# A change to a kernel

A Trainium2 kernel in raw Bass. Each change is traced through the code before it is run; then its result is given, and at the end why.

## The inputs

From the reference program:

~~~python
D_MODEL = 1024
BATCH = 1
SEQ = 1024
DEPTH = 1
GRID_W = 64
CTX_LEN = 256
H_A = 8
KV_A = 2
G_A = H_A // KV_A
DH_A = 64
WINDOW = 128
BLOCK = 128
BAND = BLOCK + 2 * WINDOW
H_B = 8
NOPE_B = 64
ROPE_B = 32
V_B = 64
Q_RANK = 384
KV_RANK = 256
MLA_SCALE = (NOPE_B + ROPE_B) ** -0.5
W_QA = H_A * DH_A
W_KA = KV_A * DH_A
W_VA = KV_A * DH_A
IN_WIDTHS = (W_QA, W_KA, W_VA, Q_RANK, KV_RANK, ROPE_B)
IN_DIM = sum(IN_WIDTHS)
SPLIT_POINTS = tuple(int(v) for v in np.cumsum(IN_WIDTHS)[:-1])
MIX_DIM = H_A * DH_A + H_B * V_B
N_EXPERTS = 16
CAP_FACTOR = 2
D_FF = 512
ROPE_BASE = 10000.0
EPS = 1e-6
CHUNK = 64
GDN_HEADS = 4
GDN_DK = 128
GDN_DV = 128
GDN_CONV = 4
ATT_HEADS = 8
ATT_DH = 64
ATT_BAND = 9
REL_CLIP = 128
D_FF_2 = 2816
FFN_CONV = 3
KEY_A = GDN_HEADS * GDN_DK
VAL_A = GDN_HEADS * GDN_DV
WIDTH_B = ATT_HEADS * ATT_DH
IN_SIZES = (KEY_A, KEY_A, VAL_A, VAL_A, GDN_HEADS, GDN_HEADS,
            WIDTH_B, WIDTH_B, WIDTH_B, D_MODEL, D_MODEL)
D_IN = sum(IN_SIZES)
def setup_inputs(seed=0):
    out = dict(first_inputs(seed))
    for name, value in second_inputs(seed + 1).items():
        if name != "x":
            out[name + "_2"] = value
    return out
def setup_inputs(seed=0):
    import zlib
    import numpy as np
    out = dict(_drawn_inputs(seed))
    spreads = {}
    factors = {'ctx': 2.696,
     'b_mod': 6.66,
     'norm_attn': 8.0,
     'norm_ffn': 6.896,
     'sink': 8.0,
     'q_norm': 8.0,
     'kv_norm': 8.0,
     'w_q_up': 2.856,
     'norm_mix_w_2': 4.714,
     'gdn_norm_w_2': 7.558,
     'norm_ffn_w_2': 13.36,
     'conv_ffn_b_2': 14.256,
     'norm_final_w_2': 7.48,
     'rel_bias_2': 3.419}
    for name, (base, spread) in spreads.items():
        noise = np.random.default_rng([zlib.crc32(name.encode()), seed]).standard_normal(out[name].shape)
        drawn = base * np.exp(spread * noise) if base else spread * noise
        out[name] = __import__('jax').numpy.asarray(drawn.astype(out[name].dtype))
    for name, factor in factors.items():
        out[name] = (out[name] * factor).astype(out[name].dtype)
    return out
~~~

## The kernel

This version passes the check below. Parts that the changes do not touch are left out, as marked.

~~~python
import numpy as np
import concourse.bass as bass
from concourse import mybir
F32 = mybir.dt.float32
BF16 = mybir.dt.bfloat16
U32 = mybir.dt.uint32
I32 = mybir.dt.int32
ALU = mybir.AluOpType
ACT = mybir.ActivationFunctionType
AX = mybir.AxisListType
P = 128
D = 1024
KD = D // P
SEQ, CTX = 1024, 256
NT, NC = SEQ // P, CTX // P
NK = NT + NC
BANK = 512
EPS = 1e-6
NEG = -1e30
# ... lines 20 to 28 left out
GH, GDK = 4, 128
CHUNK = 64
HS, DS = 8, 64
LEAD = 512
FF2 = 2816
NF2 = FF2 // P
class Chain:
    def __init__(self, eng, sem):
        self.eng, self.sem, self.n = eng, sem, 0
# ... lines 38 to 45 left out
class Core:
# ... lines 47 to 52 left out
    def sem(self, name):
        self.mine.append(self.nc.alloc_semaphore(name))
        return self.mine[-1]
    def kept_sem(self, name):
        return self.nc.alloc_semaphore(name)
# ... lines 58 to 61 left out
    def area(self, name, at, *shape, dtype=F32, parts=P):
        n = int(np.prod(shape)) * (2 if dtype == BF16 else 4) // 4
        assert at + n <= self.words, (name, at, n, self.words)
        return self.nc.alloc_sbuf_tensor_at(name, [parts, *shape], dtype, offset=self.base + 4 * at)
    def bank(self, b, n=BANK):
        return self.ps[:, BANK * b:BANK * b + n]
# ... lines 68 to 72 left out
        def _(pe):
            for i, (pieces, target, _, _) in enumerate(groups):
                if i >= 8:
                    pe.wait_ge((by_act, by_dve)[i % 2], (i - 8) // 2 + 1)
                for j, piece in enumerate(pieces):
                    m = target.shape[0]
                    last = nc.tensor.transpose(c.ps[0:m, BANK * (i % 8) + P * j:BANK * (i % 8) + P * j + P],
                                               piece, ident[:, :])
                last.then_inc(tp, 1)
        @block.scalar
        def _(act):
            for i in range(0, len(groups), 2):
                pieces, target, scale, shift = groups[i]
                act.wait_ge(tp, i + 1)
                src = c.ps[0:target.shape[0], BANK * (i % 8):BANK * (i % 8) + P * len(pieces)]
                nc.scalar.activation(target, src, ACT.Identity, scale=1.0 if scale is None else scale,
                                     bias=0.0 if shift is None else shift).then_inc(by_act, 1)
# ... lines 90 to 102 left out
def norm_tokens(c, name, x, xn, n, eps, junk, stat, before=None, arrived=None, turn=1):
# ... lines 104 to 109 left out
        def _(act):
            for t in range(n):
                if arrived is not None:
                    act.wait_ge(arrived[t], 16 * turn)
                if t:
                    act.wait_ge(sq, t)
                nc.scalar.activation(junk[:, :], x[:, t, :], ACT.Square, scale=D ** -0.5,
                                     accum_out=stat[:, 0, t:t + 1]).then_inc(sq, 1)
            act.wait_ge(sq, n)
            nc.scalar.activation(stat[:, 1, 0:n], stat[:, 0, 0:n], ACT.Sqrt, bias=eps[:, 0:1]).then_inc(sd, 1)
        @block.vector
        def _(dve):
            step = Chain(dve, link)
            dve.wait_ge(sd, 1)
            step(nc.vector.reciprocal(stat[:, 2, 0:n], stat[:, 1, 0:n]))
            for t in range(n):
                nc.vector.tensor_scalar(xn[:, t, :], x[:, t, :], stat[:, 2, t:t + 1], None, ALU.mult)
# ... lines 127 to 129 left out
    silu, spread, col, row, read, link = (c.sem(f"mod_{s}") for s in
                                          ("silu", "spread", "columns", "rows", "read", "link"))
    k.tile_in = [c.kept_sem(f"tile_in{t}") for t in range(NK)]
# ... lines 133 to 149 left out
        def _(act):
            act.wait_ge(cin, 16)
            nc.scalar.activation(k.silu_c[:, :, :], k.cond[:, :, :], ACT.Silu).then_inc(silu, 1)
# ... lines 153 to 187 left out
def project_in(c, k, d):
    nc = c.nc
    mm, vec, copied, sq, scaled, sd, rs, link, turn = (c.sem(f"in_{s}") for s in
                                                       ("product", "rotated", "copied", "squares", "scaled", "root", "recip", "banks", "link"))
    SET = 4 * BANK
    with nc.Block(no_gpsimd_drain=True) as block:
# ... lines 194 to 242 left out
        def _(act):
            n_sq = 0
            for t in range(NK):
# ... lines 246 to 257 left out
                for a, n, s in parts:
                    if n_sq:
                        act.wait_ge(sq, n_sq)
                    nc.scalar.activation(k.junk[:, 0:n], raw[:, a:a + n], ACT.Square,
                                         scale=n ** -0.5, accum_out=k.lstat[:, 0, t, s:s + 1]).then_inc(sq, 1)
                    n_sq += 1
                act.wait_ge(sq, n_sq)
                nc.scalar.activation(k.lstat[:, 1, t, 0:len(parts)], k.lstat[:, 0, t, 0:len(parts)], ACT.Sqrt,
                                     bias=k.eps[:, 0:1]).then_inc(sd, 1)
# ... lines 267 to 271 left out
def project_up(c, k, d, which):
    nc = c.nc
    mm, act_done, vec, kr, link = (c.sem(f"up{which}_{s}") for s in ("product", "copied", "rotated", "shared", "link"))
# ... lines 275 to 292 left out
        def _(act):
            for t in range(n):
                act.wait_ge(mm, t + 1)
                base = (t % 4) * 2 * BANK
                if which == "q":
                    nc.scalar.activation(k.b_tok[:, t, :, :], c.ps[:, base:base + 768].rearrange("p (h e) -> p h e", h=HB),
                                         ACT.Identity).then_inc(act_done, 1)
                else:
                    nc.scalar.activation(k.v_b[:, t, :], c.ps[:, base + 512:base + 1024], ACT.Identity).then_inc(act_done, 1)
# ... lines 302 to 328 left out
            def _(pool):
                src = k.kr_key[:, :, :].unsqueeze(2).to_broadcast([P, NK, HB, ROPE])
                for t in range(n):
                    nc.gpsimd.tensor_copy(k.b_tok[:, t, :, NOPE:QKB], src[:, t]).then_inc(kr, 1)
                pool.wait_ge(kr, n)
# ... lines 334 to 336 left out
        self.masks, self.sink, self.bias = masks, sink, bias
        self.tiles = len(values[0])
def attend_pairs(c, k, name, pairs, bufs, bias_in=None, before=None):
    nc = c.nc
    scored, apart, negmax, exped, sunk, turned, out_act, out_dve, rowed, mixed, spread, scaled, link = (
# ... lines 342 to 373 left out
    def product(v):
# ... lines 375 to 382 left out
    with nc.Block(no_gpsimd_drain=True) as block:
# ... lines 384 to 450 left out
        def _(dve):
            step = Chain(dve, link)
            for s in range(-1, n + 1):
                u = s + 1
                if u < n:
# ... lines 456 to 464 left out
                    else:
# ... lines 466 to 470 left out
                        for e in range(2):
                            step.put(nc.vector.tensor_tensor_reduce(out=pre[:, u % 2, e, 0:m], in0=scores(u, e, 0, m), in1=pair.bias[e],
                                                                    scale=1.0, scalar=NEG, op0=ALU.add, op1=ALU.max,
                                                                    accum_out=st[:, 0, e:e + 1]))
# ... lines 475 to 513 left out
def attend_latent(c, k, name, heads, bufs, before=None):
    nc = c.nc
    scored, negmax, exped, turned, out_act, out_dve, rowed, mixed, spread, scaled, link = (
# ... lines 517 to 528 left out
    def product(p):
# ... lines 530 to 543 left out
    with nc.Block(no_gpsimd_drain=True) as block:
# ... lines 545 to 629 left out
        def _(act):
            for s in range(-1, n):
# ... lines 632 to 637 left out
                if u < n:
# ... lines 639 to 642 left out
                    nc.scalar.activation(prob[:, u % 2, :], scores(u), ACT.Exp, bias=st[:, 0, u % 2:u % 2 + 1],
                                         accum_out=st[:, 1, u % 2:u % 2 + 1]).then_inc(exped, 1)
# ... lines 645 to 647 left out
def mix_out(c, k, name, aT, w, w_in_sem, gate, turn, x, out, before=None):
    nc = c.nc
    mm, read, link = (c.sem(f"{name}_{s}") for s in ("product", "read", "link"))
    with nc.Block(no_gpsimd_drain=True) as block:
# ... lines 652 to 666 left out
        def _(dve):
            for t in range(NT):
                dve.wait_ge(k.tile_in[t], 16 * turn)
                for half in range(2):
                    i = 2 * t + half
                    cols = slice(BANK * half, BANK * half + BANK)
# ... lines 673 to 690 left out
    k.w_in = c.area("w_in", F + 20480, KD, W_IN)
    k.junk = c.area("junk", F + 32000, D)
# ... lines 693 to 792 left out
def route(c, k, d):
    nc = c.nc
    logits, shifted, exped, soft, turned, idx, final, link, stored, zeroed = (
        c.sem(f"route_{s}") for s in ("logits", "shifted", "exped", "softmax", "turned", "indices", "final", "link", "xn_stored", "zeroed"))
    scratch = k.route
    aff, affT, vals, idxs, idxf, cols = scratch
    with nc.Block(no_gpsimd_drain=True) as block:
        @block.sync
        def _(sp):
            for t in range(NT):
                sp.dma_start(k.xn_dram[P * t:P * t + P, :], k.xn[:, t, :]).then_inc(stored, 16)
            sp.wait_ge(zeroed, 1)
            sp.dma_start(k.y_dram.rearrange("(t p) n -> p t n", p=P), k.zero[:, :].unsqueeze(1).to_broadcast([P, NT, D])).then_inc(stored, 16)
            sp.wait_ge(stored, 16 * (NT + 1))
# ... lines 807 to 822 left out
        def _(act):
            act.wait_ge(shifted, 1)
            nc.scalar.activation(aff[:, :, :], aff[:, :, :], ACT.Exp).then_inc(exped, 1)
# ... lines 826 to 851 left out
def experts(c, k, d):
# ... lines 853 to 857 left out
    with nc.Block(no_gpsimd_drain=True) as block:
# ... lines 859 to 957 left out
        def _(act):
            def turned(e, slot):
                act.wait_ge(s["x_turned"], e + 1)
                for q in range(4, 8):
                    last = nc.scalar.activation(xT[:, slot, q, :], c.ps[:, P * q:P * q + P], ACT.Identity,
                                                scale=k.scale_f[:, q:q + 1], bias=k.mod[:, 16 + q, 0:1])
# ... lines 964 to 967 left out
            def result(e, slot):
# ... lines 969 to 990 left out
        def _(dve):
# ... lines 992 to 1000 left out
            def result(e, slot):
# ... lines 1002 to 1016 left out
def add_experts(c, k, d):
    nc = c.nc
    link = c.sem("moe_add")
    with nc.Block(no_gpsimd_drain=True) as block:
        @block.sync
        def _(sp):
            for t in range(NT):
                sp.dma_start(k.xn[:, t, :], k.y_dram[P * t:P * t + P, :]).then_inc(k.tile_in[t], 16)
            sp.dma_start(k.norm_rows[:, :], d["norm_final"]).then_inc(k.norm_rows_in, 16)
        @block.vector
        def _(dve):
            step = Chain(dve, link)
            for t in range(NT):
                dve.wait_ge(k.tile_in[t], 16 * 3)
                step(nc.vector.tensor_tensor(k.xn[:, t, :], k.xn[:, t, :], k.gate_f[:, :], ALU.mult))
                nc.vector.tensor_tensor(k.x1[:, t, :], k.x1[:, t, :], k.xn[:, t, :], ALU.add)
def scale_rows(c, k, x, n, weights, arrived, count=16):
    nc = c.nc
    with nc.Block(no_gpsimd_drain=True) as block:
        @block.vector
        def _(dve):
            dve.wait_ge(arrived, count)
            for t in range(n):
                nc.vector.tensor_tensor(x[:, t, :], x[:, t, :], weights[:, :], ALU.mult)
def first_experts(c, k, d):
# ... lines 1042 to 1044 left out
    k.junk = c.area("junk_f", F + 24576, D)
# ... lines 1046 to 1054 left out
    k.router_in, k.norm_rows_in = c.sem("router_in"), c.kept_sem("norm_rows_in")
# ... lines 1056 to 1079 left out
def feature_rows(c, k, name, w, w_dram, n, hT, out, taps=None, acc=None, scale=None):
    nc = c.nc
    w_in = [c.sem(f"{name}_w_in{i}") for i in range(4)]
    mm, tapped, read, out_done = (c.sem(f"{name}_{s}") for s in ("product", "tapped", "read", "out"))
    K = 4
# ... lines 1085 to 1087 left out
    with nc.Block(no_gpsimd_drain=True) as block:
        @block.sync
        def _(sp):
            for slot in range(4):
                sp.dma_start(w[:, slot, :, :], w_dram[slot]).then_inc(w_in[slot], 16)
            with sp.Fori(1, n // 4) as i:
                for slot in range(4):
                    sp.wait_ge(mm, i * 4 + (slot - 3))
                    sp.dma_start(w[:, slot, :, :], w_dram[i * 4 + slot]).then_inc(w_in[slot], 16)
        @block.tensor
        def _(pe):
            with pe.Fori(0, n // 4) as i:
                for slot in range(4):
                    pe.wait_ge(w_in[slot], i * 16 + 16)
                    pe.wait_ge(read, i * 4 + (slot + 1))
                    for half in range(2):
                        for q in range(KD):
                            last = nc.tensor.matmul(both(slot)[:, BANK * half:BANK * half + BANK], w[:, slot, q, :],
                                                    hT[:, q, BANK * half:BANK * half + BANK], start=q == 0, stop=q == KD - 1)
                    last.then_inc(mm, 1)
        if taps is None:
            @block.scalar
            def _(act):
                act.sem_inc(read, 4)
                with act.Fori(0, n // 4) as i:
                    for slot in range(4):
                        act.wait_ge(mm, i * 4 + (slot + 1))
                        nc.scalar.activation(flat[:, bass.ds((i * 4 + slot) * SEQ, SEQ)], both(slot), ACT.Identity,
                                             scale=scale[:, bass.ds(i * 4 + slot, 1)]).then_inc(read, 1)
        else:
            @block.scalar
            def _(act):
                with act.Fori(0, n // 4) as i:
                    for slot in range(4):
                        f = i * 4 + slot
                        act.wait_ge(mm, f + 1)
                        nc.scalar.activation(acc[:, slot % 2, :], both(slot), ACT.Identity,
                                             scale=taps[:, bass.ds(f * K + (K - 1), 1)]).then_inc(tapped, 1)
                        act.wait_ge(out_done, f * (K - 1) + (K - 1))
                        nc.scalar.activation(flat[:, bass.ds(f * SEQ, SEQ)], acc[:, slot % 2, :], ACT.Silu)
            @block.vector
            def _(dve):
                dve.sem_inc(read, 4)
                with dve.Fori(0, n // 4) as i:
                    for slot in range(4):
                        f = i * 4 + slot
                        dve.wait_ge(tapped, f + 1)
                        for j in range(1, K):
                            if j > 1:
                                dve.wait_ge(out_done, f * (K - 1) + (j - 1))
                            nc.vector.scalar_tensor_tensor(acc[:, slot % 2, j:SEQ], both(slot)[:, 0:SEQ - j],
                                                           taps[:, bass.ds(f * K + (K - 1 - j), 1)], acc[:, slot % 2, j:SEQ],
                                                           ALU.mult, ALU.add).then_inc(out_done, 1)
                        dve.wait_ge(out_done, f * (K - 1) + (K - 1))
                        dve.sem_inc(read, 1)
def token_rows(c, k, name, hT, w, w_sem, width, finish):
    nc = c.nc
    mm, read = c.sem(f"{name}_product"), c.sem(f"{name}_read")
    with nc.Block(no_gpsimd_drain=True) as block:
        @block.tensor
        def _(pe):
            pe.wait_ge(w_sem, 16)
            for t in range(NT):
                if t >= 4:
                    pe.wait_ge(read, t - 3)
# ... lines 1153 to 1157 left out
                last.then_inc(mm, 1)
        @block.scalar
        def _(act):
            for t in range(NT):
                act.wait_ge(mm, t + 1)
                finish(act, t, c.ps[:, 2 * BANK * (t % 4):2 * BANK * (t % 4) + width]).then_inc(read, 1)
def unit_rows(c, k, qkT, n, sq, root):
    nc = c.nc
    squared, summed, rooted, link, scaled = (c.sem(f"unit_{s}") for s in ("squared", "summed", "rooted", "link", "scaled"))
    with nc.Block(no_gpsimd_drain=True) as block:
        @block.scalar
        def _(act):
            def root_of(f):
                act.wait_ge(summed, f + 1)
                if f >= 2:
                    act.wait_ge(scaled, f - 1)
                s = float(GDK) if f < GH else 1.0
                nc.scalar.activation(root[:, f % 2, :], c.ps[:, SEQ * (f % 4):SEQ * (f % 4) + SEQ], ACT.Sqrt, scale=s,
                                     bias=(k.eps_q if f < GH else k.eps)[:, 0:1]).then_inc(rooted, 1)
            for f in range(n):
                if f >= 2:
                    act.wait_ge(summed, f - 1)
                nc.scalar.activation(sq[:, f % 2, :], qkT[:, f, :], ACT.Square).then_inc(squared, 1)
# ... lines 1181 to 1184 left out
        def _(pe):
            for f in range(n):
                pe.wait_ge(squared, f + 1)
                if f >= 4:
                    pe.wait_ge(rooted, f - 3)
                for half in range(2):
                    at = SEQ * (f % 4) + BANK * half
                    last = nc.tensor.matmul(c.ps[:, at:at + BANK], k.ones[:, :], sq[:, f % 2, BANK * half:BANK * half + BANK],
                                            start=True, stop=True)
                last.then_inc(summed, 1)
        @block.vector
        def _(dve):
            step = Chain(dve, link)
            for f in range(n):
                dve.wait_ge(rooted, f + 1)
                step(nc.vector.reciprocal(root[:, f % 2, :], root[:, f % 2, :]))
                nc.vector.tensor_tensor(qkT[:, f, :], qkT[:, f, :], root[:, f % 2, :], ALU.mult).then_inc(scaled, 1)
def delta_gates(c, k, ba):
    nc = c.nc
    a1, e1, l1, g1, s1, r1, link, x1 = (c.sem(f"gates_{s}") for s in ("linear", "exp", "log", "gate", "sums", "read", "link", "decays"))
    G = k.gates
    T = NT * GH
    with nc.Block(no_gpsimd_drain=True) as block:
        @block.vector
        def _(dve):
# ... lines 1210 to 1228 left out
            nc.vector.tensor_tensor(G[:, 7, :], c.ps[:, T:2 * T], G[:, 2, :], ALU.add).then_inc(r1, 1)
# ... lines 1230 to 1234 left out
        def _(act):
# ... lines 1236 to 1241 left out
            nc.scalar.activation(G[:, 8, :], G[:, 8, :], ACT.Ln, bias=k.ones[:, 0:1]).then_inc(l1, 1)
# ... lines 1243 to 1247 left out
        def _(pe):
            pe.wait_ge(g1, 1)
            for i, lhsT in enumerate((k.tri, k.same, k.first_half, k.second_half)):
                last = nc.tensor.matmul(c.ps[:, T * i:T * i + T], lhsT[:, :], G[:, 1, :], start=True, stop=True)
            last.then_inc(s1, 1)
# ... lines 1253 to 1258 left out
        def _(dve):
            for t in range(NT):
                nc.vector.tensor_tensor(kb[:, t], ktok[:, t], v(0, t), ALU.mult)
                nc.vector.tensor_tensor(vtok[:, t], vtok[:, t], v(0, t), ALU.mult)
# ... lines 1263 to 1268 left out
        def _(dve):
            for t in range(NT):
                nc.vector.tensor_tensor(kb[:, t], ktok[:, t], v(5, t), ALU.mult).then_inc(link, 1)
                dve.wait_ge(link, t + 1)
                nc.vector.tensor_tensor(ktok[:, t], ktok[:, t], v(4, t), ALU.mult)
def delta_inverse(c, k, qT, kT, kbT, kbg, vb, PT, UV, WT, w):
    nc = c.nc
    spread, made, exps, at, masked, one, base, t1, t1_out, z, sub, fin, uv_out, wt_out = (
        c.sem(f"inv_{s}") for s in ("spread", "made", "decay", "rows", "masked", "first", "base", "t1", "t1_out", "z", "sub", "final", "uv_out", "wt_out"))
    gtri, E, LT, Lm, U, X, T = w
    LV = 6
    def bank(t, b):
        return c.bank(4 * (t % 2) + b)
# ... lines 1282 to 1286 left out
    with nc.Block(no_gpsimd_drain=True) as block:
        @block.gpsimd
        def _(pool):
            for t in range(NT):
                pool.wait_ge(at, 2 * t + 1)
                if t >= 2:
                    pool.wait_ge(fin, t - 1)
                for l in range(LV):
                    nc.gpsimd.tensor_tensor(hd(Lm[:, t % 2, l, :]), hd(LT[:, t % 2, :]),
                                            k.level[:, l, :].unsqueeze(1).to_broadcast([P, GH, P]), ALU.mult).then_inc(masked, 1)
            pool.wait_ge(masked, LV * NT)
        @block.tensor
        def _(pe):
            for pair in pairs:
                for t in pair:
# ... lines 1302 to 1311 left out
                    last.then_inc(made, 1)
                for t in pair:
# ... lines 1314 to 1317 left out
                    last.then_inc(one, 1)
# ... lines 1319 to 1349 left out
        def _(act):
            for pair in pairs:
                for t in pair:
                    act.wait_ge(made, t + 1)
                    if t >= 2:
                        act.wait_ge(at, 2 * (t - 1))
                    for h in range(GH):
                        last = nc.scalar.activation(E[:, t % 2, P * h:P * h + P], bank(t, 0)[:, P * h:P * h + P], ACT.Exp,
                                                    bias=k.gates[:, 2, GH * t + h:GH * t + h + 1])
# ... lines 1359 to 1367 left out
        def _(dve):
            for pair in pairs:
                for t in pair:
                    if t >= 2:
                        dve.wait_ge(made, t - 1)
# ... lines 1373 to 1382 left out
                for t in pair:
                    dve.wait_ge(one, t + 1)
                    nc.vector.tensor_tensor(hd(X[:, t % 2, :]), wide, hd(bank(t, 3)), ALU.subtract)
                    nc.vector.tensor_tensor(hd(U[:, t % 2, :]), wide, hd(Lm[:, t % 2, 0, :]), ALU.subtract).then_inc(base, 1)
                for l in range(1, LV):
                    for t in pair:
# ... lines 1389 to 1391 left out
                        nc.vector.tensor_tensor(U[:, t % 2, :], U[:, t % 2, :], bank(t, 1), ALU.subtract).then_inc(sub, 1)
# ... lines 1393 to 1395 left out
def delta_scan(c, k, qT, kd, PT, UV, WT, S, Sg, Us, o, tq):
    nc = c.nc
    ws, us, ku, st, sg, ot, link, qs = (c.sem(f"scan_{s}") for s in ("ws", "u", "ku", "state", "decayed", "out", "link", "qs"))
    N = SEQ // CHUNK
    with nc.Block(no_gpsimd_drain=True) as block:
# ... lines 1401 to 1424 left out
        def _(pool):
            for n in range(N):
                t, r = n // 2, n % 2
                pool.wait_ge(st, n + 1)
                if n:
                    pool.wait_ge(ku, n)
                d = k.chunk_decay[:, r, GH * t:GH * t + GH].unsqueeze(2).to_broadcast([P, GH, P])
                nc.gpsimd.tensor_tensor(Sg[:, :].rearrange("p (h n) -> p h n", h=GH), S[:, :].rearrange("p (h n) -> p h n", h=GH), d,
                                        ALU.mult).then_inc(sg, 1)
        @block.vector
        def _(dve):
            hd = lambda x: x.rearrange("p (h n) -> p h n", h=GH)
            nc.vector.memset(S[:, :], 0.0).then_inc(st, 1)
            for n in range(N):
# ... lines 1439 to 1441 left out
                nc.vector.tensor_tensor(hd(Us[rows, :]), UV[rows, t], hd(c.ps[rows, 0:BANK]), ALU.subtract).then_inc(us, 1)
# ... lines 1443 to 1447 left out
                nc.vector.tensor_tensor(S[:, :], Sg[:, :], c.bank(2), ALU.add).then_inc(st, 1)
                dve.wait_ge(link, n + 1)
                dve.wait_ge(ot, 2 * n + 1)
                nc.vector.tensor_tensor(o[rows, t], hd(tq[rows, :]), hd(c.ps[rows, 3 * BANK:4 * BANK]), ALU.add).then_inc(ot, 1)
def gated_norm(c, k, o, z, tmp, cols):
    nc = c.nc
    sums, rooted, link = (c.sem(f"gnorm_{s}") for s in ("sums", "root", "link"))
    T = NT * GH
    with nc.Block(no_gpsimd_drain=True) as block:
        @block.vector
        def _(dve):
# ... lines 1459 to 1464 left out
            dve.sem_inc(sums, 1)
            dve.wait_ge(rooted, 1)
# ... lines 1467 to 1471 left out
        def _(act):
            act.wait_ge(sums, 1)
            nc.scalar.activation(cols[:, 1, :], cols[:, 0, :], ACT.Sqrt, scale=1.0 / GDK, bias=k.eps[:, 0:1]).then_inc(rooted, 1)
def mix_branches(c, k, d, hT, aT, bT, wg, wa, wb, sig):
    nc = c.nc
    mm, sg, mul, out_s = (c.sem(f"branch_{s}") for s in ("product", "sigmoid", "scaled", "out"))
    with nc.Block(no_gpsimd_drain=True) as block:
        @block.sync
        def _(sp):
            for dst, src, s in k.branch_loads:
                sp.dma_start(dst, src).then_inc(s, 16)
        @block.tensor
        def _(pe):
            for s in k.branch_in:
                pe.wait_ge(s, 16)
            for t in range(NT):
                for half in range(2):
# ... lines 1489 to 1491 left out
                    cols = slice(BANK * half, BANK * half + BANK)
# ... lines 1493 to 1495 left out
                    last.then_inc(mm, 1)
        @block.scalar
        def _(act):
            for i in range(2 * NT):
                act.wait_ge(mm, i + 1)
                if i >= 2:
                    act.wait_ge(out_s, i - 1)
                nc.scalar.activation(sig[:, i % 2, :], c.ps[:, 4 * BANK * (i % 2):4 * BANK * (i % 2) + 2 * BANK], ACT.Sigmoid).then_inc(sg, 1)
        @block.vector
        def _(dve):
            for t in range(NT):
                for half in range(2):
                    i = 2 * t + half
                    dve.wait_ge(sg, i + 1)
                    for b in range(2):
                        at = BANK * (4 * half + 2 + b)
                        nc.vector.tensor_tensor(sig[:, half, BANK * b:BANK * b + BANK], sig[:, half, BANK * b:BANK * b + BANK],
                                                c.ps[:, at:at + BANK], ALU.mult).then_inc(mul, 1)
                dve.wait_ge(mul, 4 * (t + 1))
                for half in range(2):
                    v = lambda b: sig[:, half, BANK * b:BANK * b + BANK].rearrange("p (q n) -> p q n", q=4)
                    nc.vector.tensor_tensor(hT[:, 4 * half:4 * half + 4, P * t:P * t + P], v(0), v(1), ALU.add).then_inc(out_s, 1)
def ffn_up(c, k, d, hT, w, actT, acc):
    nc = c.nc
    w_in = [c.sem(f"ffn_w_in{i}") for i in range(2)]
    mm, tapped, conv, silu, done = (c.sem(f"ffn_{s}") for s in ("product", "tapped", "convolved", "silu", "done"))
    K = 3
    flat = actT.rearrange("p n t -> p (n t)")
    def rows(slot, g):
        return c.ps[:, 4 * BANK * slot + SEQ * g:4 * BANK * slot + SEQ * g + SEQ]
    with nc.Block(no_gpsimd_drain=True) as block:
        @block.sync
        def _(sp):
            for slot in range(2):
                sp.dma_start(w[:, slot, :, :], d["w_ffn"][slot]).then_inc(w_in[slot], 16)
            with sp.Fori(1, NF2 // 2) as i:
                for slot in range(2):
                    sp.wait_ge(mm, i * 2 + (slot - 1))
                    sp.dma_start(w[:, slot, :, :], d["w_ffn"][i * 2 + slot]).then_inc(w_in[slot], 16)
        @block.tensor
        def _(pe):
            with pe.Fori(0, NF2 // 2) as i:
                for slot in range(2):
                    f = i * 2 + slot
                    pe.wait_ge(w_in[slot], i * 16 + 16)
                    pe.wait_ge(conv, f * 4 + 4)
                    for g in range(2):
                        for half in range(2):
                            for q in range(KD):
                                last = nc.tensor.matmul(rows(slot, g)[:, BANK * half:BANK * half + BANK], w[:, slot, KD * g + q, :],
                                                        hT[:, q, BANK * half:BANK * half + BANK], start=q == 0, stop=q == KD - 1)
                    last.then_inc(mm, 1)
        @block.scalar
        def _(act):
            with act.Fori(0, NF2 // 2) as i:
                for slot in range(2):
                    f = i * 2 + slot
                    act.wait_ge(mm, f + 1)
                    act.wait_ge(done, f + 1)
                    for g in range(2):
                        nc.scalar.activation(acc[:, slot, g, :], rows(slot, g), ACT.Identity,
                                             scale=k.ffn_taps[:, bass.ds((f * 2 + g) * 4 + 2, 1)],
                                             bias=k.ffn_taps[:, bass.ds((f * 2 + g) * 4 + 3, 1)]).then_inc(tapped, 1)
                    act.wait_ge(conv, f * 4 + 10)
                    nc.scalar.activation(acc[:, slot, 0, :], acc[:, slot, 0, :], ACT.Silu).then_inc(silu, 1)
        @block.vector
        def _(dve):
            dve.sem_inc(conv, 8)
            dve.sem_inc(done, 2)
            with dve.Fori(0, NF2 // 2) as i:
                for slot in range(2):
                    f = i * 2 + slot
                    for g in range(2):
                        dve.wait_ge(tapped, f * 2 + (g + 1))
                        for j in (1, 2):
                            if j == 2:
                                dve.wait_ge(conv, f * 4 + (8 + 2 * g + 1))
                            nc.vector.scalar_tensor_tensor(acc[:, slot, g, j:SEQ], rows(slot, g)[:, 0:SEQ - j],
                                                           k.ffn_taps[:, bass.ds((f * 2 + g) * 4 + (2 - j), 1)],
                                                           acc[:, slot, g, j:SEQ], ALU.mult, ALU.add).then_inc(conv, 1)
# ... lines 1576 to 1626 stand in the diff
        @block.sync
        def _(sp):
            for dst, src in pairs:
                sp.dma_start(dst, src).then_inc(stored, 16)
            sp.wait_ge(stored, 16 * len(pairs))
def load_all(c, loads):
    with c.nc.Block(no_gpsimd_drain=True) as block:
        @block.sync
        def _(sp):
            for dst, src, s in loads:
                sp.dma_start(dst, src).then_inc(s, 16)
def second_block(c, k, d, out):
    nc = c.nc
    at = [k.F2]
    def put(name, *shape, dtype=F32):
# ... lines 1642 to 1646 left out
    def loaded(name, *shape, dtype=F32):
        t = put(name, *shape, dtype=dtype)
        loads.append((t[:], d[name]))
# ... lines 1650 to 1653 left out
    k.conv_taps, k.ffn_taps = loaded("conv_taps", 12 * 4), loaded("ffn_taps", 2 * NF2 * 4)
# ... lines 1655 to 1657 left out
    k.ba, k.cols = put("ba", NT, 2 * GH), put("cols", 2, NT * GH)
    k.second_in, k.n_second = c.sem("second_in"), len(loads)
    A = at[0]
    assert A <= k.F
    x2 = k.x1
    k.x_dram = nc.dram_tensor("x_rows", (SEQ, D), F32).ap()
    hT_dram = nc.dram_tensor("h_rows", (P, KD, SEQ), F32).ap()
    store_rows(c, "x2", [(k.x_dram[P * t:P * t + P, :], x2[:, t, :]) for t in range(NT)])
    top = c.words - NT * D
    xn = c.area("xn2", top, NT, D)
    k.junk = c.area("junk2", top - D, D)
    norm_tokens(c, "norm_2", x2, xn, NT, k.eps, k.junk, k.stat)
    with nc.Block(no_gpsimd_drain=True) as block:
        @block.sync
        def _(sp):
            for dst, src in loads:
                sp.dma_start(dst, src).then_inc(k.second_in, 16)
        @block.vector
        def _(dve):
            nc.vector.memset(k.ones[:, :], 1.0)
            nc.vector.memset(k.eps_q[:, :], EPS * GDK)
            dve.wait_ge(k.second_in, 16 * len(loads))
    hT = c.area("hT2", A, KD, SEQ)
    M = A + 8192
# ... lines 1682 to 1685 left out
    feat = c.area("featT", M, 12, SEQ)
    ring = c.area("feat_ring", M + 12288, 4, KD, P)
    acc = c.area("feat_acc", M + 16384, 2, SEQ)
    feature_rows(c, k, "delta_feat", ring, d["w_feat"], 12, hT, feat[:, :, :], k.conv_taps, acc)
    w_z = c.area("w_z", M + 12288, KD, 520)
    z = c.area("z_tok", M + 20480, NT, GH, GDK)
# ... lines 1692 to 1700 left out
    root = c.area("unit_root", M + 14336, 2, SEQ)
# ... lines 1702 to 1724 left out
    gated_norm(c, k, o, z, c.area("gnorm_tmp", W, 2, BANK), k.cols)
# ... lines 1726 to 1731 left out
    qkT = c.area("band_qkT", M, 8, SEQ)
    w_v = c.area("w_v", M + 8192, KD, 512)
    v = c.area("band_v", M + 12288, NT, 512)
    bias = c.area("band_bias", M + 16384, HS, 5 * P)
    ring = c.area("band_ring", M + 21504, 4, KD, P)
    load_all(c, [(hT[:, :, :], hT_dram, h_in[0]), (w_v[:, :, :], d["w_vb"], h_in[1]), (bias[:, :, :], d["bias"], h_in[2])])
    with nc.Block(no_gpsimd_drain=True) as block:
        @block.tensor
        def _(pe):
            pe.wait_ge(h_in[0], 16)
# ... lines 1742 to 1744 left out
    bufs = (c.area("band_prob", M + 8192, 2, 2, 5 * P), c.area("band_probT", M + 21504, 2, 10 * P), c.area("band_cols", M + 24064, 4, 5, 2),
            c.area("row_scales_2", M + 24128, 2, P), c.area("band_pre", M + 24448, 2, 2, 5 * P))
    pairs = []
    for i in range(HS // 2):
        for qt in range(NT):
# ... lines 1750 to 1756 left out
            pairs.append(Pair([qkT[64 * e:64 * e + 64, i, P * qt:P * qt + P] for e in range(2)], [(e, a, key[e][:, a:b]) for e, a, b in cuts],
                              [[v[:, t, 64 * (2 * i + e):64 * (2 * i + e) + 64] for t in range(lo, qt + 1)] for e in range(2)],
                              obT[:, i, P * qt:P * qt + P],
                              bias=[bias[:, 2 * i + e, P * (5 - n):5 * P] for e in range(2)]))
    attend_pairs(c, k, "band", pairs, bufs, bias_in=h_in[2])
    w_ga, w_gb = c.area("w_ga", M, KD, D), c.area("w_gb", M + 8192, KD, D)
    w_a, w_b = c.area("w_a", M + 16384, 4, D), c.area("w_b", M + 20480, 4, D)
    k.branch_in = [c.sem(f"branch_w_in{i}") for i in range(4)]
    k.branch_loads = [(t[:, :, :], d[n], s) for t, n, s in zip((w_ga, w_gb, w_a, w_b), ("w_ga", "w_gb", "w_a", "w_b"), k.branch_in)]
    mix_branches(c, k, d, hT, k.oaT, obT, (w_ga, w_gb), w_a, w_b, c.area("sigmoids", M + 24576, 2, D))
    mixT = c.area("mixT", M + 8192, KD, SEQ)
    groups = [([hT[:, q, P * t:P * t + P] for t in g4(t0)], mixT[:, q, P * t0:P * t0 + BANK], None, None) for t0 in (0, 4) for q in range(KD)]
    transpose_groups(c, "turn_mix", groups, k.ident)
    w_o, x = c.area("w_out_2", M, KD, D), c.area("x_2", M + 16384, NT, D)
    o_in = c.sem("w_out_2_in")
    def out_loads(sp):
        sp.dma_start(w_o[:, :, :], d["w_out_2"]).then_inc(o_in, 16)
        for t in range(NT):
            sp.dma_start(x[:, t, :], k.x_dram[P * t:P * t + P, :]).then_inc(k.tile_in[t], 16)
    mix_out(c, k, "mix_2", mixT, w_o, o_in, None, 4, x, x, before=out_loads)
    k.x3 = x
    if LAST <= 4: return
    store_rows(c, "x3", [(k.x_dram[P * t:P * t + P, :], x[:, t, :]) for t in range(NT)])
    k.junk = c.area("junk3", M, D)
    norm_tokens(c, "norm_3", x, x, NT, k.eps, k.junk, k.stat)
    groups = [([x[:, t, P * q:P * q + P] for t in g4(t0)], hT[:, q, P * t0:P * t0 + BANK], k.norm_ffn2[:, q:q + 1], None)
              for t0 in (0, 4) for q in range(KD)]
    transpose_groups(c, "turn_h4", groups, k.ident)
    actT = c.area("actT", c.words - NF2 * SEQ, NF2, SEQ)
    ring = c.area("ffn_ring", M, 2, 2 * KD, P)
    acc = c.area("ffn_acc", M + 4096, 2, 2, SEQ)
# ... lines 1788 to 1799 stand in the diff
    x["w_feat"] = slices(w[:, 0:1536], P)
    x["w_z"] = by_rows(w[:, 1536:2056])
    x["w_qkb"] = slices(w[:, 2056:3080], P)
    x["w_vb"] = by_rows(w[:, 3080:3592])
    x["w_ga"], x["w_gb"] = by_rows(w[:, 3592:4616]), by_rows(w[:, 4616:5640])
    x["conv_taps"] = np.ascontiguousarray(a["conv_qkv_w"][0].T.reshape(12, P, 4).transpose(1, 0, 2).reshape(P, 48))
    x["dt_bias"], x["a_log"], x["gdn_norm"] = rows(a["dt_bias"][0]), rows(a["a_log"][0]), rows(a["gdn_norm_w"][0])
    x["norm_mix"], x["norm_ffn2"] = columns(a["norm_mix_w"][0]), columns(a["norm_ffn_w"][0])
    x["w_a"], x["w_b"], x["w_out_2"] = by_rows(a["w_branch_a"][0]), by_rows(a["w_branch_b"][0]), by_rows(a["w_out"][0])
    up = a["w_up"][0].reshape(KD, P, 2, NF2, P)
# ... lines 1810 to 1816 stand in the diff
    bias = a["rel_bias"][0][:, np.clip(LEAD + r - j, -128, 128) + 128]
    seen = np.where(r < CHUNK, j < LEAD + CHUNK, j >= CHUNK)
    x["bias"] = np.ascontiguousarray(np.where(seen[None], bias, np.float32(NEG)).transpose(1, 0, 2))
    i, o = np.arange(P)[:, None], np.arange(P)[None, :]
    same = i // CHUNK == o // CHUNK
    x["tri"] = (same & (i <= o)).astype(np.float32)
    x["same"] = same.astype(np.float32)
    x["first_half"] = np.broadcast_to(i < CHUNK, (P, P)).astype(np.float32)
    x["second_half"] = np.broadcast_to(i >= CHUNK, (P, P)).astype(np.float32)
    x["mask_up"] = np.tile(np.where(same & (o >= i), 0.0, NEG), (1, GH)).astype("bfloat16")
    lv = [((i >> l) + 1 == (o >> l)) & ((i >> l) % 2 == 0) for l in range(6)]
    x["level"] = np.ascontiguousarray(np.stack(lv, 1).astype(np.float32))
def constants(c, k, d):
    at = [0]
    def put(name, *shape, dtype=F32, parts=P):
        n = int(np.prod(shape)) * (2 if dtype == BF16 else 4) // 4
# ... lines 1833 to 1836 left out
    k.eps, k.stat, k.tmp = put("eps", 1), put("stat", 3, NK), put("tmp", D)
    def loaded(name, *shape, dtype=F32):
        t = put(name, *shape, dtype=dtype)
        k.constants.append((t[:], d[name]))
# ... lines 1841 to 1847 left out
    k.gate_a, k.gate_f = loaded("gate_a", D), loaded("gate_f", D)
# ... lines 1849 to 1870 left out
def rope_tables(dim, heads_first=False):
# ... lines 1872 to 1875 left out
    for a, p in enumerate((pos // 64, pos % 64)):
# ... lines 1877 to 1879 left out
    return np.ascontiguousarray(table.reshape(NT, P, 2, dim).transpose(1, 0, 2, 3))
def columns(v):
    return np.ascontiguousarray(v.reshape(-1, P).T)
# ... lines 1883 to 1932 left out
~~~

## The check

Each version is built for the chip and then run in the instruction-level simulator with its race detector on. The run must end, and the outputs must be finite and agree with the reference within bounds. A version can fail by a data race, a semaphore race, a deadlock, NaN or inf, wrong values, a read of memory that it has not written, or a refusal by the build. The simulator fills memory that was never written with NaN and refuses most reads of bytes that still belong to an earlier tile.

## Change 1, to the kernel above

~~~diff
--- before.py
+++ after.py
@@ -1576,51 +1576,155 @@
                     dve.wait_ge(silu, f + 1)
                     dve.wait_ge(conv, f * 4 + 12)
                     nc.vector.tensor_tensor(flat[:, bass.ds(f * SEQ, SEQ)], acc[:, slot, 0, :], acc[:, slot, 1, :], ALU.mult).then_inc(done, 1)
-def ffn_down(c, k, d, actT, w, x):
-    nc = c.nc
-    mm, read, used = c.sem("down_product"), c.sem("down_read"), c.sem("down_used")
-    w_in = [c.sem(f"down_w_in{i}") for i in range(4)]
-    N = NF2 // 2
+def ffn_down(c, k, d, actT, w, sums, x, stat, junk, out):
+    nc = c.nc
+    RING, N, H = 8, NF2 // 2, BANK
+    w_in = [c.sem(f"down_w_in{i}") for i in range(RING)]
+    used, a_summed, b_summed, made, added, squared, meaned, rooted, inverted, scaled, stored = (
+        c.sem(f"down_{s}") for s in ("used", "a_summed", "b_summed", "product", "added", "squared", "mean", "root", "inverse", "scaled",
+                                     "stored"))
+    A11, A12, A21, A22 = (lambda j, a=a, b=b: actT[:, N * b + j, H * a:H * a + H] for a in range(2) for b in range(2))
+    B11, B12, B21, B22 = ((0, 0), (0, 1), (1, 0), (1, 1))
+    PRODUCTS = (((A11,), None, (B12, B22), ALU.subtract, ((0, 1, ALU.add), (1, 1, ALU.add))),
+                ((A11, A22), ALU.add, (B11, B22), ALU.add, ((0, 0, ALU.add), (1, 1, ALU.add))),
+                ((A11, A12), ALU.add, (B22,), None, ((0, 0, ALU.subtract), (0, 1, ALU.add))),
+                ((A12, A22), ALU.subtract, (B21, B22), ALU.add, ((0, 0, ALU.add),)),
+                ((A22,), None, (B21, B11), ALU.subtract, ((0, 0, ALU.add), (1, 0, ALU.add))),
+                ((A21, A22), ALU.add, (B11,), None, ((1, 0, ALU.add), (1, 1, ALU.subtract))),
+                ((A21, A11), ALU.subtract, (B11, B12), ALU.add, ((1, 1, ALU.add),)))
+    STEPS = 7 * N
+    arrived, a_count, b_count, n_in, n_a, n_b = [], [], [], [0] * RING, 0, 0
+    for s in range(STEPS):
+        left, _, right, _, _ = PRODUCTS[s // N]
+        n_in[s % RING] += 16 * len(right)
+        n_a, n_b = n_a + len(left) - 1, n_b + len(right) - 1
+        arrived.append(n_in[s % RING])
+        a_count.append(n_a)
+        b_count.append(n_b)
+    with_sum = [s for s in range(STEPS) if len(PRODUCTS[s // N][0]) == 2]
+    def added_upto(p, t):
+        return sum(4 * len(PRODUCTS[i][4]) for i in range(p)) + len(PRODUCTS[p][4]) * (t + 1)
+    def wait_used(eng, s):
+        if s % N == N - 1:
+            eng.wait_ge(made, 4 * (s // N + 1))
+        else:
+            eng.wait_ge(used, s + 1 - s // N)
     with nc.Block(no_gpsimd_drain=True) as block:
         @block.sync
         def _(sp):
-            for i in range(2 * N):
-                j = i - 4
-                if j >= 0 and j % N == N - 1:
-                    sp.wait_ge(mm, NT * (j // N + 1))
-                elif j >= 0:
-                    sp.wait_ge(used, j + 1 - j // N)
-                sp.dma_start(w[:, i % 4, :, :], d["w_down_2"][i // N, i % N]).then_inc(w_in[i % 4], 16)
-                if 4 <= i < 4 + NT:
-                    t = i - 4
-                    sp.dma_start(x[:, t, :], k.x_dram[P * t:P * t + P, :]).then_inc(k.tile_in[t], 16)
-            sp.dma_start(k.norm_rows2[:, :], d["norm_final_2"]).then_inc(k.norm_rows_in, 16)
+            for s in range(STEPS):
+                if s >= RING:
+                    wait_used(sp, s - RING)
+                for i, (kh, dh) in enumerate(PRODUCTS[s // N][2]):
+                    sp.dma_start(w[:, s % RING, i, :], d["w_down_2"][N * kh + s % N, dh]).then_inc(w_in[s % RING], 16)
+                if s == RING - 1:
+                    for t in range(NT):
+                        sp.dma_start(x[:, t, :], k.x_dram[P * t:P * t + P, :]).then_inc(k.tile_in[t], 16)
+                    sp.dma_start(k.norm_rows2[:, :], d["norm_final_2"]).then_inc(k.norm_rows_in, 16)
+            for t in range(NT):
+                sp.wait_ge(scaled, t + 1)
+                sp.dma_start(out[0, P * t:P * t + P, :], x[:, t, :]).then_inc(stored, 16)
+            sp.wait_ge(stored, 16 * NT)
+        @block.gpsimd
+        def _(pool):
+            for i, s in enumerate(with_sum):
+                (one, two), op, _, _, _ = PRODUCTS[s // N]
+                if i >= 4:
+                    wait_used(pool, with_sum[i - 4])
+                nc.gpsimd.tensor_tensor(sums[:, i % 4, :], one(s % N), two(s % N), op).then_inc(a_summed, 1)
         @block.tensor
         def _(pe):
-            for i in range(2 * N):
-                half, g = i // N, i % N
-                pe.wait_ge(w_in[i % 4], 16 * (i // 4 + 1))
-                for j in range(2):
-                    for t in range(NT):
-                        if half and g == 0 and j == 0:
-                            pe.wait_ge(read, t + 1)
-                        last = nc.tensor.matmul(c.bank(t), actT[:, 2 * g + j, P * t:P * t + P], w[:, i % 4, j, :],
-                                                start=g == 0 and j == 0, stop=g == N - 1 and j == 1)
-                        if g == N - 1 and j == 1 and t < NT - 1:
-                            last.then_inc(mm, 1)
-                if g == N - 1:
-                    last.then_inc(mm, 1)
+            for s in range(STEPS):
+                p, j = s // N, s % N
+                left, _, right, _, _ = PRODUCTS[p]
+                if len(right) == 2:
+                    pe.wait_ge(b_summed, b_count[s])
                 else:
+                    pe.wait_ge(w_in[s % RING], arrived[s])
+                if len(left) == 2:
+                    pe.wait_ge(a_summed, a_count[s])
+                    stationary = sums[:, (a_count[s] - 1) % 4, :]
+                else:
+                    stationary = left[0](j)
+                for t in range(4):
+                    if j == 0 and p >= 2:
+                        pe.wait_ge(added, added_upto(p - 2, t))
+                    last = nc.tensor.matmul(c.bank(4 * (p % 2) + t), stationary[:, P * t:P * t + P], w[:, s % RING, 0, :],
+                                            start=j == 0, stop=j == N - 1)
+                    if j == N - 1:
+                        last.then_inc(made, 1)
+                if j < N - 1:
                     last.then_inc(used, 1)
         @block.vector
         def _(dve):
-            for i in range(2 * NT):
-                t, half = i % NT, i // NT
-                if half == 0:
-                    dve.wait_ge(k.tile_in[t], 16 * k.turn_down)
-                dve.wait_ge(mm, i + 1)
-                cols = slice(BANK * half, BANK * half + BANK)
-                nc.vector.tensor_tensor(x[:, t, cols], x[:, t, cols], c.bank(t), ALU.add).then_inc(read, 1)
+            def b_sum(s):
+                _, _, right, op, _ = PRODUCTS[s // N]
+                if len(right) == 2:
+                    dve.wait_ge(w_in[s % RING], arrived[s])
+                    nc.vector.tensor_tensor(w[:, s % RING, 0, :], w[:, s % RING, 0, :], w[:, s % RING, 1, :], op).then_inc(b_summed, 1)
+            def add(p, t):
+                if p == 0:
+                    for a in (0, 1):
+                        dve.wait_ge(k.tile_in[4 * a + t], 16 * k.turn_down)
+                dve.wait_ge(made, 4 * p + t + 1)
+                for a, b, op in PRODUCTS[p][4]:
+                    to = x[:, 4 * a + t, H * b:H * b + H]
+                    nc.vector.tensor_tensor(to, to, c.bank(4 * (p % 2) + t), op).then_inc(added, 1)
+            def mean(t):
+                dve.wait_ge(squared, {0: 2 * t + 2, 1: 8 + 4 + t % 4 + 1}[t // 4])
+                nc.vector.tensor_tensor(stat[:, 2, t:t + 1], stat[:, 0, t:t + 1], stat[:, 1, t:t + 1], ALU.add).then_inc(meaned, 1)
+            def scale(t):
+                dve.wait_ge(rooted, t + 1)
+                nc.vector.reciprocal(stat[:, 4, t:t + 1], stat[:, 3, t:t + 1]).then_inc(inverted, 1)
+                dve.wait_ge(inverted, t + 1)
+                nc.vector.scalar_tensor_tensor(x[:, t, :], x[:, t, :], stat[:, 4, t:t + 1], k.norm_rows2[:, :], ALU.mult,
+                                               ALU.mult).then_inc(scaled, 1)
+            for s in range(3):
+                b_sum(s)
+            for s in range(STEPS):
+                p, j = s // N, s % N
+                if s + 3 < STEPS:
+                    b_sum(s + 3)
+                if p and j < 4:
+                    add(p - 1, j)
+                if p == 5 and j == 4:
+                    dve.wait_ge(k.norm_rows_in, 32)
+                if p == 5 and 4 <= j < 8:
+                    mean(j - 4)
+                    scale(j - 4)
+            for t in range(6):
+                if t < 4:
+                    add(6, t)
+                if 1 <= t < 5:
+                    mean(t + 3)
+                if t >= 2:
+                    scale(t + 2)
+        @block.scalar
+        def _(act):
+            def square(t, b):
+                nc.scalar.activation(junk[:, :], x[:, t, H * b:H * b + H], ACT.Square, scale=D ** -0.5,
+                                     accum_out=stat[:, b, t:t + 1]).then_inc(squared, 1)
+            def root(t):
+                act.wait_ge(meaned, t + 1)
+                nc.scalar.activation(stat[:, 3, t:t + 1], stat[:, 2, t:t + 1], ACT.Sqrt, bias=k.eps[:, 0:1]).then_inc(rooted, 1)
+            for t in range(4):
+                act.wait_ge(added, added_upto(4, t))
+                for b in range(2):
+                    if t or b:
+                        act.wait_ge(squared, 2 * t + b)
+                    square(t, b)
+                root(t)
+            for t in range(4, 8):
+                act.wait_ge(added, added_upto(5, t - 4))
+                act.wait_ge(squared, 8 + t - 4)
+                square(t, 0)
+            for t in range(4, 9):
+                if t < 8:
+                    act.wait_ge(added, added_upto(6, t - 4))
+                    act.wait_ge(squared, 12 + t - 4)
+                    square(t, 1)
+                if t > 4:
+                    root(t - 1)
 def store_rows(c, name, pairs):
     stored = c.sem(f"{name}_stored")
     with c.nc.Block(no_gpsimd_drain=True) as block:
@@ -1788,12 +1892,9 @@
     ffn_up(c, k, d, hT, ring, actT[:, :, :], acc)
     k.turn_down = 5
     x = c.area("x_3", A, NT, D)
-    k.norm_rows2 = c.area("norm_rows2", M + 4096, D)
-    k.junk = c.area("junk4", M + 5120, D)
-    ffn_down(c, k, d, actT, c.area("down_ring", M, 4, 2, BANK), x)
-    norm_tokens(c, "norm_4", x, x, NT, k.eps, k.junk, k.stat)
-    scale_rows(c, k, x, NT, k.norm_rows2, k.norm_rows_in, 32)
-    store_rows(c, "result", [(out[0, P * t:P * t + P, :], x[:, t, :]) for t in range(NT)])
+    k.norm_rows2 = c.area("norm_rows2", M + 10240, D)
+    ffn_down(c, k, d, actT, c.area("down_ring", M, 8, 2, BANK), c.area("down_sums", M + 8192, 4, BANK), x,
+             c.area("down_stat", M + 11264, 5, NT), c.area("junk4", M + 11328, BANK), out)
 def layout_second(x, a):
     a = {n[:-2]: v for n, v in a.items() if n.endswith("_2")}
     w = a["w_in"][0]
@@ -1810,7 +1911,7 @@
     x["w_ffn"] = np.ascontiguousarray(up.transpose(3, 1, 2, 0, 4).reshape(NF2, P, 2 * KD, P))
     taps = np.concatenate([a["conv_ffn_w"][0], a["conv_ffn_b"]], 0).reshape(4, 2, NF2, P)
     x["ffn_taps"] = np.ascontiguousarray(taps.transpose(3, 2, 1, 0).reshape(P, -1))
-    x["w_down_2"] = np.ascontiguousarray(a["w_down"][0].reshape(NF2 // 2, 2, P, 2, BANK).transpose(3, 0, 2, 1, 4))
+    x["w_down_2"] = np.ascontiguousarray(a["w_down"][0].reshape(NF2, P, 2, BANK).transpose(0, 2, 1, 3))
     x["norm_final_2"] = rows(a["norm_final_w"])
     x["qb_scale"] = np.ascontiguousarray(np.broadcast_to(np.array([DS ** -0.5] * 4 + [1.0] * 4, np.float32), (P, 8)))
     r, j = np.arange(P)[:, None], np.arange(5 * P)[None, :]
~~~

### Trace

1. Hunks in order.
- `ffn_down` is rewritten as seven products of 11 steps. It uses an 8-slot weight ring `w`, 4 `sums` slots, `stat` [5,8], `junk` [512] and all eight PSUM banks. It has 19 semaphores and streams the result to `out`.
- The call site drops `norm_tokens`, `scale_rows` and `store_rows`, and moves `norm_rows2`, the ring, stat and junk.
- The host layout of `w_down_2` becomes [22, 2, 128, 512].

2. Are the values right? `A11..A22` are (token half a, feature half b) and the B pairs are (feature half, column half).
- Products: A11(B12-B22) goes to C12+, C22+. (A11+A22)(B11+B22) goes to C11+, C22+. (A11+A12)B22 goes to C11-, C12+. (A12-A22)(B21+B22) goes to C11+. A22(B21-B11) goes to C11+, C21+. (A21+A22)B11 goes to C21+, C22-. (A21-A11)(B11+B12) goes to C22+.
- These are Strassen's identities with the right signs.
- The layout `reshape(NF2, P, 2, BANK).transpose(0, 2, 1, 3)`, indexed by `[N * kh + s % N, dh]`, gives [128,512] for feature tile `N*kh+j`, which matches `actT[:, N*b+j]`. The algebra closes.

3. Space.
- The ring is M to M+8192, sums reach M+10240, norm rows M+11264, stat M+11304, and junk M+11328 to M+11840.
- Nothing overlaps within this list. `actT` starts at `c.words - 22528`, but A and `c.words` depend on left-out lines, so that total cannot be formed.
- The earlier block used M to M+8192 beside `actT`.

4. Ring reuse.
- Step 8 waits `used >= 1`, which step 0 gives. Step 18 reuses the slot of step 10, a last step, and waits `made >= 4`. Step 76 waits on step 68 (p=6, j=2): used >= 69-6 = 63.
- Increments through step 68: 69 steps less 6 last steps is 63.
- Two DMAs share `w_in[slot]`, but `arrived` is the sum of both, and the next pair is issued only after PE used the slot. The wait is exact.

5. Pool sums.
- Slot `i % 4` is rewritten after `wait_used(with_sum[i-4])`, and PE reads `(a_count[s]-1) % 4`.
- The first is step 11: a_count 1, slot 0. All operands are SBUF fp32, so GpSimd may run it.

6. PSUM.
- Product p uses banks 4*(p%2)+t. PE at j=0, p>=2 waits `added_upto(p-2, t)`.
- For p=2, t=0 that is 2, which is add(0,0)'s two increments.
- DVE reads bank t only after `made >= 4p+t+1`, while PE goes on to other banks. No collision.

7. Deadlock?
- b_sum(s+3) needs the load of s+3, which needs PE step s-5. PE then needs b_summed already issued and adds from p'-2, issued a product earlier.
- At p=5, j=4, DVE waits norm rows (32, sent at s=7), then `squared >= 2`. ACT needs added_upto(4,0), done at j=0. `root(0)` needs `meaned >= 1`, which `mean(0)` gives before `scale(0)` waits.
- Tail: at t=1 DVE does add(6,1) and mean(4), which waits 13. ACT square(4,1) gives 13. At t=5 ACT squares and then takes root(4), which needs meaned 5. At t=5 DVE does scale(7), and ACT's trip t=8 does root(7). No cycle.

8. Norm chain.
- `junk` rewrites wait on `squared` (1, 2, ..., 8, 9, ..., 16). Both stat rows are written before the mean reads them.
- Rows 0-3 are complete after product 4, so scaling them in place during product 5 does not meet a later add. For tokens 4-7, `square(t,0)` reads the left half while product 6 writes only the right.
- Output DMA waits `scaled`. These close.

9. Accumulation into `x` by DVE itself. `nc.vector.tensor_tensor(to, to, c.bank(...), op).then_inc(added, 1)` reads what an earlier add wrote, and DVE never waits on `added`. The Trainium skill's Vector engine page says the drain does not make a same-engine read after write safe and that the vendor compiler treats it as needing a semaphore; it also measured that one intervening op removes the stale read. So for each shared target, which wait orders the pair?

10. add(1,t) after add(0,t), shared target (1,1).
- It waits `made` of product 1, whose step 21 waited b_summed for b_sum(21).
- That op is issued at iteration 18, after add(0,3) at 14. A path exists.

11. add(2,t) after add(1,t), shared target (0,0), for t=0 region `x[:, 0, 0:512]`.
- add(1,0) is issued at iteration 22 and add(2,0) at 33. add(2,0) waits `made >= 9`, from step 32.
- Product 2 has `(B22,)` as right, so PE waits only `w_in`, `a_summed` and `added_upto(0, t)`. Pool and SP wait only `used` and `made`.
- The last b_summed PE saw is step 21's, issued before iteration 22. DVE's own waits in between are `w_in` for b_sum(33) to b_sum(36), fed by SP after used(25) to used(28).
- None of these leads back to add(1,0). Nothing but queue position orders this pair.

12. The other pairs.
- add(3,t) is covered by b_sum(43), issued after add(2,3). add(4,t) is covered by b_sum(54).
- add(5,t) shares (1,0) with add(4,t); product 5 has no B sum either, but mean(3) waited `squared >= 8`, and ACT had waited added_upto(4,3).
- add(6,t) is covered by b_sum(76). Step 11 is the single gap.

13. Is queue position enough? The printed code consistently adds waits on its own engine: `dve.wait_ge(link, t + 1)` before rewriting `ktok`, `if t: act.wait_ge(sq, t)` for the mere rewrite of `junk`, and `step(...)` in `add_experts`. That suggests the detector wants a semaphore path. The many intervening ops make stale values unlikely, so the symptom would be a reported race rather than wrong numbers.

14. Forecast: values, counts and waits across engines hold. The accumulation in step 11 has no ordering wait and is met on every schedule, so a data race is the likeliest result. A pass remains possible if the detector trusts in-order execution on one engine.

Verdict before the run: it fails with a data race (chance of passing: 36 in 100).

### Result

The version failed with a data race.

~~~text
RaceCondition: Single-core race (core 0)
READ(x_3_16152) without proper synchronization with prior op WRITE(x_3_16152) which is DVE instruction #1910, but this READ is only synchronized with DVE instructions through #1909.
Prior Instruction I-17025 : DVE TensorTensor wait:S[down_product]>=5 out=[dt.float32@x_3_16152_set:[[8192, 128], [1, 512]]] in=[dt.float32@x_3_16152_set:[[8192, 128], [1, 512]], dt.float32@banks_set+2048:[[4096, 128], [1, 512]]] op=AluOpType.add  update:S[down_added]++1
Current Instruction I-17045 : DVE TensorTensor wait:S[down_product]>=9 out=[dt.float32@x_3_16152_set:[[8192, 128], [1, 512]]] in=[dt.float32@x_3_16152_set:[[8192, 128], [1, 512]], dt.float32@banks_set:[[4096, 128], [1, 512]]] op=AluOpType.subtract  update:S[down_added]++1
~~~

## Trying a fix

Step 11 found it. Instruction I-17025 (`down_product` >= 5) is add(1,0); I-17045 (`down_product` >= 9) is add(2,0), subtracting into the same `x` region. DVE needs its own `added` wait before every accumulation; `added_upto(p - 1, t)` counts exactly through the previous product's add.

~~~diff
--- before.py
+++ after.py
@@ -1667,4 +1667,6 @@
                     for a in (0, 1):
                         dve.wait_ge(k.tile_in[4 * a + t], 16 * k.turn_down)
+                if p:
+                    dve.wait_ge(added, added_upto(p - 1, t))
                 dve.wait_ge(made, 4 * p + t + 1)
                 for a, b, op in PRODUCTS[p][4]:
~~~

Each add now waits for increments that DVE queued earlier, so every older write to its target is covered and no cycle can form. For add(2,0) the count is 8 + 2 = 10, reached by add(1,0). Later increments come from the same in-order engine, as for the waits PE makes. The scaling in place is already ordered through `squared` and `rooted`. A second fault in the untested tail or the unprinted space total is the remaining risk; a pass is likely. Chance of passing: 87 in 100.

The patched version passed the check.

The run confirms that ordering DVE's own adds clears the race; the patched version was not run on a chip. The patch cures the fault and keeps the whole change. "Before every accumulation" is false: step 12 shows paths for the other pairs, so only product 2's adds gain order. "Each add now waits" is also false: `if p:` leaves out product 0. No other place needs mending.

## Why change 1 failed

The rule is from the message: queue position on VectorE does not synchronize a read with an earlier write. A semaphore path must lead from the completed write to the next read of its bytes, or an explicit drain must stand between them.

The removed `ffn_down` added to each column half once, so no such pair existed there.

On a chip the Trainium skill's Vector engine page measured stale same-engine reads only back to back, and one intervening DVE op removed them. Eleven stand between here, so harm is unlikely (not run), though the page says the vendor's compiler still wants a semaphore.

The trace in hindsight. The forecast was right, and step 11 decided it.

Step 8 is false: junk waits "(1, 2, ..., 8, 9, ..., 16)" end at 15, since 16 squares make 15 rewrites. Step 11's list, "DVE's own waits in between are `w_in`", omits `made >= 6`, 7 and 8 in `add(1, 1)` to `add(1, 3)`; none leads back. Step 1's "moves `norm_rows2`, the ring" is false for the ring, which stays at M and grows from 4 slots to 8.

The doubt in step 13, whether one engine's queue suffices, is settled for the checker. Step 3 left the space total open; the patched version passed with the same areas.

To carry over. When one VectorE queue accumulates repeatedly into the same SBUF region, look for a semaphore path from each write to the next read of it, for every pair. A path borrowed from another producer, such as the B sums here, vanishes in the product that skips it.
